# A change to a kernel

A Trainium2 kernel in raw Bass. Each change is traced through the code before it is run; then its result is given, and at the end why.

## The inputs

From the reference program:

~~~python
D_MODEL = 1024
BATCH = 1
SEQ = 1024
DEPTH = 1
DEC_BATCH = 1
DEC_SEQ = 32
PAST_LEN = 128
CHUNK = 64
D_MIX = D_MODEL
W_A = D_MIX // 2
W_B = D_MIX - W_A
LRU_BLOCKS = 8
LRU_BW = W_A // LRU_BLOCKS
CONV_W = 4
LRU_C = 8.0
H_B = 4
DK = W_B // H_B
DV = W_B // H_B
N_ADA = 6
PEER_HEADS = 8
N_KEYS = 128
N_EXPERTS = N_KEYS * N_KEYS
D_QUERY = 256
PEER_TOPK = 16
PEER_BLOCK = 128
EPS = 1e-6
OFF_XA = 0
OFF_GA = OFF_XA + W_A
OFF_Q = OFF_GA + W_A
OFF_K = OFF_Q + W_B
OFF_V = OFF_K + W_B
OFF_O = OFF_V + W_B
OFF_I = OFF_O + W_B
OFF_F = OFF_I + H_B
N_IN = OFF_F + H_B
kernel_name = 'hybrid_rglru_mlstm_peer_stream'
~~~

The reference program's inputs, by name, type and shape:

~~~text
x_prompt: float32 [1, 1024, 1024]
x_sample: float32 [1, 32, 1024]
c_prompt: float32 [1, 1024]
c_sample: float32 [1, 1024]
state_lru_h: float32 [1, 1, 512]
state_lru_conv: float32 [1, 1, 3, 512]
state_mlstm_C: float32 [1, 1, 4, 128, 128]
state_mlstm_n: float32 [1, 1, 4, 128]
state_mlstm_m: float32 [1, 1, 4]
norm1_w: float32 [1, 1024]
ada_w: float32 [1, 1024, 6144]
ada_b: float32 [1, 6144]
w_in: float32 [1, 1024, 3080]
b_in: float32 [1, 3080]
conv_w: float32 [1, 4, 512]
conv_b: float32 [1, 512]
lru_wr: float32 [1, 8, 64, 64]
lru_br: float32 [1, 512]
lru_wi: float32 [1, 8, 64, 64]
lru_bi: float32 [1, 512]
lru_lambda: float32 [1, 512]
mlstm_norm_w: float32 [1, 512]
w_out: float32 [1, 1024, 1024]
norm2_w: float32 [1, 1024]
peer_wq: float32 [1, 1024, 2048]
peer_k1: float32 [1, 128, 128]
peer_k2: float32 [1, 128, 128]
peer_u: float32 [1, 16384, 1024]
peer_v: float32 [1, 16384, 1024]
final_norm_w: float32 [1024]
~~~

## The kernel

This version passes the check below. Parts that the changes do not touch are left out, as marked.

~~~python
from contextlib import ExitStack
import concourse.bass as bass
from concourse import mybir
F32 = mybir.dt.float32
BF16 = mybir.dt.bfloat16
I32 = mybir.dt.int32
U32 = mybir.dt.uint32
ALU = mybir.AluOpType
ACT = mybir.ActivationFunctionType
AXX = mybir.AxisListType.X
P = 128
D = 1024
KD = D // P
SEQ, DEC = 1024, 32
T = SEQ + DEC
NT = SEQ // P + 1
# ... lines 17 to 19 left out
PAD = CONV_W - 1
LRU_C = 8.0
H_B = 4
DK = P
N_IN = 2 * W_A + 4 * W_B + 2 * H_B
HEADS, TOPK = 8, 16
GROUPS = P // DEC
S_STEPS = HEADS // GROUPS
# ... lines 28 to 34 stand in the diff
N_PRM = 162
ZG = [(0, 384), (384, 384), (768, 288)]
QT = T // 4
# ... lines 38 to 48 left out
ROUTE_AT = {1: -7, 2: 5, 3: 11, 4: 22, 5: 36, 6: 50, 7: 64, 8: 78, 9: 92, 10: 106, 11: 120,
            12: 133, 13: 146, 14: 159, 15: 172}
ROUTE_AT.update({m: 184 + 16 * (m - 16) for m in range(16, (NT - 1) * HEADS + S_STEPS)})
# ... lines 52 to 58 stand in the diff
        (1, 1, H_B), (1, 1, W_A), (1, 1, PAD, W_A), (1, 1, H_B, DK, DK), (1, 1, H_B, DK), (1, 1, H_B)]
def rows(t):
    return P if t < NT - 1 else DEC
ORDER = [NT - 1] + list(range(NT - 1))
def stream(t):
    return 0 if t < NT - 1 else 1
def build(nc, A, outs):
    with ExitStack() as ctx:
# ... lines 67 to 71 left out
        top_dram = nc.dram_tensor("top_dram", (H_B, T), F32, kind="Internal").ap()
        x1_dram = nc.dram_tensor("x1_dram", (T, D), F32, kind="Internal").ap()
        r_hT = sb("r_hT", [P, KD * T])
        r_qk = sb("r_qk", [P, NT * D])
        r_vo = sb("r_vo", [P, NT * (4 * 129 + 512)])
        r_yT = sb("r_yT", [P, KD * T])
        r_w = sb("r_w", [P, 12288])
# ... lines 79 to 84 left out
        kwj = sb("kwj", [P, P])
# ... lines 86 to 93 left out
        hT = r_hT[:, :].rearrange("p (k t) -> p k t", k=KD)
        xin = r_vo[:, 0:NT * D].rearrange("p (t d) -> p t d", t=NT)
        ada = [a.rearrange("p (k n) -> p k n", k=KD) for a in (
            r_qk[:, 0:4096], r_qk[:, 4096:8192], r_w[:, 4096:8192])]
        ada_half = [r_w[:, 8192 + i * 2048:10240 + i * 2048].rearrange("p (k n) -> p k n", k=4) for i in range(2)]
        abias = r_yT[0:2, 2048:4096].rearrange("p (b n) -> p b n", b=4)
        modrow = r_yT[0:2, 0:2048].rearrange("p (b n) -> p b n", b=4)
        acc = [r_yT[:, 7424 + s * 512:7936 + s * 512] for s in range(2)]
        late_bias, late_row = ([r_wq[:, a + i * 256:a + (i + 1) * 256] for i in range(2)] for a in (0, 512))
        sq_junk = r_yT[:, 5120:6144]
        wblk = r_w[:, 0:8192].rearrange("p (s k n) -> p s k n", s=8, k=KD)
        qk = r_qk[:, :].rearrange("p (t a h n) -> p t a h n", t=NT, a=2, h=H_B)
        y_rows = r_yT[:, 0:SEQ * FT].rearrange("p (t f n) -> p f t n", t=NT - 1, f=FT)
        y_last = r_yT[:, SEQ * FT:T * FT].rearrange("p (f n) -> p f n", f=FT)
        lru = [r_vo[:, i * XL:(i + 1) * XL] for i in range(8)] + [r_yT[:, 4 * T + i * XL:4 * T + (i + 1) * XL] for i in range(3)]
        xpad, ga, uu = lru[0:2], lru[2:4], lru[4:6]
        rr, ii, aa, dd, pp = lru[6], lru[7], lru[8], lru[9], lru[10]
        wv = r_w[:, 4096:8192].rearrange("p (k n) -> p k n", k=KD)
        wo = r_w[:, 8192:12288].rearrange("p (k n) -> p k n", k=KD)
        vext = r_vo[:, 0:NT * 516].rearrange("p (t h e) -> p t h e", t=NT, h=H_B)
        og = r_vo[:, NT * 516:NT * 1028].rearrange("p (t n) -> p t n", t=NT)
        ra = [r_yT[0:8, (4 + i) * T:(5 + i) * T] for i in range(4)]
# ... lines 116 to 122 stand in the diff
        xr = [hT[:, i:i + 2, 512:SEQ] for i in (4, 6)]
        a2b = r_wr[:, :]
        cst = r_wq[:, :].rearrange("p (b h e) -> p b h e", b=4, h=H_B)
        wout = r_w[:, 0:8192].rearrange("p (c k n) -> p c k n", c=2, k=KD)
# ... lines 127 to 134 stand in the diff
        def work(n):
            bat[0] += n
# ... lines 137 to 160 left out
        h2Ts = r_yT[:, SEQ * FT:SEQ * FT + KD * DEC].rearrange("p (k c) -> p k c", k=KD)
        qs = [r_wr[:, 3 * QC:3 * QC + HEADS * DEC], r_qs[:, :]]
        at = [0]
        def col(n):
            at[0] += n
            return prm[:, at[0] - n:at[0]]
# ... lines 167 to 206 left out
        ps = ctx.enter_context(nc.psum_tensor("ps", [P, 8, 512], F32))
# ... lines 208 to 220 left out
        z_mm, z_ev, lg_mm, lg_ev = (sem(n) for n in ("z_mm", "z_ev", "lg_mm", "lg_ev"))
# ... lines 222 to 227 left out
        k_tr, kw_ready, s_mm, d_exp, p_ready, c_mm, c_upd, n_mm, i_mm, n_ev, nd_done, h_ready, h_sq = (
            sem(n) for n in ("k_tr", "kw_ready", "s_mm", "d_exp", "p_ready", "c_mm", "c_upd",
                             "n_mm", "i_mm", "n_ev", "nd_done", "h_ready", "h_sq"))
        h_rt, y_ready, y_tr, y_ev = sem("h_rt"), sem("y_ready"), sem("y_tr"), sem("y_ev")
# ... lines 232 to 260 left out
            def link(self, ins):
                self.mark(ins)
                self.need()
# ... lines 264 to 267 left out
        def h2h(t, c):
            if t < NT - 1 and c == 0:
                return r_yT[:, t * 512:(t + 1) * 512]
            return r_vo[:, NT * 516 - 548:NT * 516 - 36] if c == 0 else og[:, t, :]
        def y_tile(t, k):
            if k >= FT:
                return og[:, t, (k - FT) * P:(k - FT) * P + rows(t)]
# ... lines 275 to 281 left out
            p = number(t, h) % HEADS
            return t - 1 if t and p == HEADS - 2 else HEADS - 1 if (t, p) == (NT - 2, HEADS - 1) else None
        def query_bank(m):
            return 4 if m else 6
        def turn_bank(t, j):
            return 7 if t else 7 - j
        def score_bank(m):
            return 5 if m else 7
        place, uses, last_use = [], [], []
        free = [(i - RING, i) for i in range(RING)]
        turns = [0] * PLACES
        for n in range(N_SLOTS):
            free += [(n - PLACES, RING + i) for i in range(PLACES - RING) if n == JOIN]
# ... lines 295 to 311 left out
        spans = {}
        for n, x in enumerate(slots):
            spans.setdefault((x[0], x[2] // 2), []).append(n)
# ... lines 315 to 327 left out
        lb = ["xa0", "ga0", "xa1", "G0", "ga1", "xa2", "q0", "G1", "ga2", "xa3", "q1", "G2", "ga3", "q2", "q3", "G3",
              "k0", "k1", "k2", "k3"]
        zblocks = [b for b in lb if b[0] != "G"]
        zcol = {"xa": 0, "ga": 4, "q": 8, "k": 12}
        def project_bank(t, c):
            return 3 if t else 6 + c
        VO, ZIF = 51, 45
        units = [(1, 1), (0, 0), (0, 1)] + [(i, 0) for i in range(1, NT)] + [(i, 1) for i in range(2, NT)]
        vo_bank = [(3, 6, 7, 2)[j % 4] for j in range(14)] + [7, 6, 7, 6]
        V_UNITS = 3 + NT - 1
        def evicted(i, n):
            return VO + units.index((i, n)) + 1
        def blk(b):
            return b[:-1], int(b[-1]), (zcol[b[:-1]] + int(b[-1]))
# ... lines 342 to 344 left out
        def _(sp):
            sp.dma_start(prm[:, 0:N_PRM], A["params"]).then_inc(ld_prm, 16)
            bias_rows = A["ada_b"][0].rearrange("(b n) -> b n", b=12)
            for t in range(NT):
                sp.dma_start(xin[0:rows(t), t, :], x_rows[t]).then_inc(ld_x[t // 3], 16)
            def load_block(b):
                sp.dma_start(ada[b], A["ada_w"][b].rearrange("p (k n) -> p k n", k=KD)).then_inc(ada_ld[b], 16)
            def load_halves(b):
                w = A["ada_w"][b].rearrange("p (k n) -> p k n", k=KD)
                for i in range(2):
                    if b == 4:
                        sp.wait_ge(ada_mm, 4)
                    elif b >= 5:
                        sp.wait_ge(half_done[i], b - 4)
                    sp.dma_start(ada_half[i], w[:, 4 * i:4 * i + 4, :]).then_inc(half_ld[i], 16)
            def load_z(i):
                if i >= 8:
                    sp.wait_ge(z_mm, 3 * (i - 7))
                elif i >= 4:
# ... lines 364 to 366 left out
            def halves_to(dst, src, done):
                for q in range(2):
                    sp.dma_start(dst[64 * q:64 * q + 64], src[256 * q:256 * q + 256].partition_broadcast(64)).then_inc(done, 16)
# ... lines 370 to 408 left out
            sp.wait_ge(z_mm, VO + V_UNITS)
# ... lines 410 to 413 left out
            def load_x(t):
# ... lines 415 to 418 left out
                sp.dma_start(xr[t % 2][0:rows(t)], x_rows[t].rearrange("t (c n) -> t c n", c=2)).then_inc(xr_ld[t % 2], 16)
            def store_x1(t):
                sp.wait_ge(x1_ready, t + 1)
                sp.dma_start(x1_dram[t * P:t * P + rows(t), :].rearrange("t (c n) -> t c n", c=2),
                             xr[t % 2][0:rows(t)]).then_inc(x1_st[t % 2], 16)
            sp.wait_ge(z_mm, VO + 2 * NT)
# ... lines 425 to 430 left out
            sp.wait_ge(c_upd, NT)
# ... lines 432 to 483 left out
        def _(pool):
# ... lines 485 to 500 left out
            pool.wait_ge(z_ev, ZIF)
# ... lines 502 to 506 left out
            pool.dma_start(cst[:, 2, :, 0:DK], A["state_mlstm_C"][0, 0].rearrange("h k v -> k h v")).then_inc(st_ld, 16)
            pool.dma_start(cst[:, 2, :, DK:DK + 1], A["state_mlstm_n"][0, 0].rearrange("h (k j) -> k h j", j=1),
                           allow_slow_non_contiguous=True).then_inc(st_ld, 16)
            def store(dst, src):
                n_out[0] += 16
                pool.dma_start(dst, src, allow_slow_non_contiguous=True).then_inc(out_st, 16)
# ... lines 513 to 517 left out
            def mod_rows(dst, c, s, n, done):
                src = mod_dram[s, c * D:(c + 1) * D].partition_broadcast(n)
                pool.dma_start(dst[0:n], src if dst is a2b else src.rearrange("p (c n) -> p c n", c=2)).then_inc(done, 16)
            def store_state(s, b):
                store(outs[4 + 5 * s][0, 0].rearrange("h k v -> k h v"), cst[:, b, :, 0:DK])
                store(outs[5 + 5 * s][0, 0].rearrange("h (k j) -> k h j", j=1), cst[:, b, :, DK:DK + 1])
# ... lines 524 to 532 left out
            def cut_future(i):
                r = rows(ORDER[i])
                pool.wait_ge(d_exp, i + 1)
                nc.gpsimd.affine_select(out=decay[0:r, :, 0:r], in_=decay[0:r, :, 0:r], compare_op=ALU.is_ge, fill=0.0, base=0,
# ... lines 537 to 539 left out
            pool.wait_ge(c_upd, 1)
# ... lines 541 to 543 left out
            pool.wait_ge(z_ev, VO + 2 * NT)
            for dst, c in ((g1p, 2), (a2b, 4), (sh2b, 3)):
                mod_rows(dst, c, 0, P, bcp_ld)
# ... lines 547 to 549 left out
            for n, (t, h, g, c, b, m) in enumerate(slots):
                i = place[n]
                if n == 0 or m != slots[n - 1][5]:
# ... lines 553 to 562 stand in the diff
                                        bass.IndirectOffsetOnAxis(gidx_t[:, t % 2, h, c:c + 1], 0)).then_inc(e_ld[i], 16)
            pool.wait_ge(out_st, n_out[0])
        @block.tensor
        def _(pe):
# ... lines 567 to 587 left out
            def turn_x(t):
                r = rows(t)
# ... lines 590 to 615 left out
            def z_bank():
                u = unit[0]
                unit[0] += 1
                if u >= 4:
                    pe.wait_ge(z_ev, u - 3)
# ... lines 621 to 670 left out
            def value_gate(j):
# ... lines 672 to 677 left out
                if prior:
                    pe.wait_ge(z_ev, VO + (3 if prior[-1] == 1 else prior[-1] + 1))
# ... lines 680 to 683 left out
                else:
                    pe.wait_ge(z_ev, 48 if bank == 3 else VO)
                if j == 0:
                    pe.wait_ge(vo_ld[1], 16)
                if i == 0:
                    pe.wait_ge(vo_ld[0], 32)
                    for k in range(KD):
                        for q in range(4):
                            m = nc.tensor.matmul(ps[32 * q:32 * q + 32, bank, 0:256], hT[:, k, SEQ:T],
# ... lines 693 to 706 left out
            def turn_keys(i):
                t = ORDER[i]
                r = rows(t)
# ... lines 710 to 714 left out
            def products(i):
                t = ORDER[i]
                r = rows(t)
                pe.wait_ge(kw_ready, i + 1)
# ... lines 719 to 727 stand in the diff
                    m = nc.tensor.matmul(dst, kw[0:r, h, :], vext[0:r, t, h, :], start=True, stop=True)
                m.then_inc(c_mm, 1)
            def heads(i):
                t = ORDER[i]
                r = rows(t)
                if i >= 1:
                    pe.wait_ge(n_ev, i)
                    pe.wait_ge(nd_done, i)
                else:
                    pe.wait_ge(z_ev, VO + 14)
                pe.wait_ge(p_ready, i + 1)
                for h in range(H_B):
# ... lines 740 to 748 stand in the diff
                    m = nc.tensor.matmul(dst, qk[:, t, 0, h, 0:r], cst[:, src, h, :], start=True, stop=True)
                m.then_inc(i_mm, 1)
            def turn_y(i):
                t = ORDER[i]
                r = rows(t)
                pe.wait_ge(y_ready, i + 1)
                if i >= 1:
                    pe.wait_ge(y_ev, i)
                for j in range(4):
                    m = nc.tensor.transpose(ps[:, 1, j * P:j * P + r], og[0:r, t, j * P:(j + 1) * P], ident[0:r, 0:r])
                m.then_inc(y_tr, 1)
            def project(t, c, ks=range(KD)):
                r = rows(t)
                if t == 0 and ks[0] == 0:
                    pe.wait_ge(wout_ld[c], 16)
                pe.wait_ge(y_ev, t + 2 if t < NT - 1 else 1)
                pe.wait_ge(z_ev, VO + 2 * NT)
                bank = project_bank(t, c)
                if t and ks[0] == 0:
                    pe.wait_ge(o_ev, 2 * t + c)
                if t == NT - 1:
                    for k in range(KD):
                        for j in range(4):
                            m = nc.tensor.matmul(ps[32 * j:32 * j + 32, bank, 0:256], y_tile(t, k),
                                                 wout[:, j // 2, k, 256 * (j % 2):256 * (j % 2) + 256],
                                                 start=k == 0, stop=k == KD - 1)
                    m.then_inc(o_mm, 2)
                    return
                for k in ks:
                    m = nc.tensor.matmul(ps[0:r, bank, :], y_tile(t, k), wout[:, c, k, :], start=k == 0, stop=k == KD - 1)
                if k == KD - 1:
                    m.then_inc(o_mm, 1)
            def turn(t, j, r):
                pe.wait_ge(h2_ready, t + 1)
                if t:
                    pe.wait_ge(h2_ev, t * 2 + j)
                if t == 2:
                    pe.wait_ge(s_ev, 1)
                if t >= 2:
                    pe.wait_ge(f_var, t - 1)
                for k in range(4):
                    m = nc.tensor.transpose(ps[:, turn_bank(t, j), k * P:k * P + r],
                                            h2h(t, j)[0:r, k * P:(k + 1) * P], ident[0:r, 0:r])
                m.then_inc(h2_tr, 1)
# ... lines 793 to 799 left out
            def query(t, h, p):
# ... lines 801 to 822 left out
            def scores(t, h):
                m = number(t, h)
                pe.wait_ge(q_sb, m + 2)
                pe.wait_ge(r_cp, m + 1)
                for c in range(2):
                    q = qts[:, c, :] if t < NT - 1 else qs[c][:, h * P:(h + 1) * P]
                    nc.tensor.matmul(ps[:, score_bank(m), c * P:(c + 1) * P], q, kTt[:, c, :], start=True, stop=True)
                for c in range(2):
                    mm = nc.tensor.matmul(ps[:, query_bank(m), 384:385], qsq[:, c, :], ones[:, 0:1], start=c == 0, stop=c == 1)
                mm.then_inc(r_mm, 1)
            def turn_places(m):
                pe.wait_ge(idx_x, m + 1)
                if m:
                    pe.wait_ge(gate_ready, m)
                for k in range(4):
                    mm = nc.tensor.matmul(ps[k * DEC:(k + 1) * DEC, 6, 16:32], sel32, xi[:, :, k:NG:4],
                                          start=True, stop=True)
                mm.then_inc(idx_t, 1)
            def turn_gates(m):
                pe.wait_ge(gate_x, m + 1)
                pe.wait_ge(idx_ready, m + 1)
                for k in range(4):
                    mm = nc.tensor.matmul(ps[k * DEC:(k + 1) * DEC, 6, 32:48], sel32, xg[:, :, k:NG:4],
                                          start=True, stop=True)
                mm.then_inc(gate_t2, 1)
# ... lines 848 to 853 left out
            def mix(s):
                t, h, q, _, _, _ = slots[s]
# ... lines 856 to 861 stand in the diff
                    mm = nc.tensor.matmul(ps[c * DEC:(c + 1) * DEC, q // 2, (q % 2) * QC:(q % 2 + 1) * QC], diag[:, s % 4, :],
# ... lines 863 to 871 left out
            pe.wait_ge(ld_nw, 32)
# ... lines 873 to 916 stand in the diff
                    if s - ROUTE_AT[m] == 0 and m < number(NT - 1, 0):
                        query(*tile_head(m), tile_head(m)[0] % 2)
# ... lines 919 to 922 left out
                mix(s)
# ... lines 924 to 931 stand in the diff
                    if s - ROUTE_AT[m] == 4:
                        scores(*tile_head(m))
                    if s - ROUTE_AT[m] == piece(m):
# ... lines 935 to 940 stand in the diff
                    sum_squares(t - 1, 4)
            sum_squares(NT - 1, 1)
        @block.scalar
        def _(act):
# ... lines 945 to 951 left out
            def squares(g):
                act.wait_ge(ld_x[g], 48)
                for t in range(3 * g, 3 * g + 3):
                    r = rows(t)
                    if t:
                        act.wait_ge(x_sq, t)
                    nc.scalar.activation(sq_junk[0:r], xin[0:r, t, :], ACT.Square, accum_out=ssq[0:r, t:t + 1]).then_inc(x_sq, 1)
# ... lines 959 to 962 left out
            def evict_x(t):
                r = rows(t)
# ... lines 965 to 988 left out
            def evac_z(b):
                nonlocal unit
                kind, j, cb = blk(b)
                if kind == "xa":
                    dst, off = xpad[j % 2], PAD
                    if j >= 2:
                        act.wait_ge(conv_done, j - 1)
                elif kind == "ga":
                    dst, off = ga[j % 2], 0
                    if j >= 2:
                        act.wait_ge(lru_y, 2 * (j - 1))
                else:
                    dst = qk[:, :, 0 if kind == "q" else 1, j, :]
                scale, bias = (DK ** -0.5, binq[:, j:j + 1]) if kind == "q" else (1.0, binT[:, cb:cb + 1])
                for c0, n in ZG:
# ... lines 1004 to 1014 left out
                    m.then_inc(z_ev, 1)
                    unit += 1
            def gates(f):
                if f:
                    act.wait_ge(lru_scan, f)
                for w, (dst, bias) in enumerate(((rr, hbr), (ii, hbi))):
                    for g in range(3):
                        v = f * 6 + w * 3 + g
                        act.wait_ge(lg_mm, v + 1)
                        nc.scalar.activation(dst[:, g * LG:(g + 1) * LG], ps[:, 4 + v % 3, 0:LG], ACT.Tanh, scale=0.5,
                                             bias=bias[:, f:f + 1]).then_inc(lg_ev, 1)
# ... lines 1026 to 1040 left out
            for b in lb:
# ... lines 1042 to 1045 left out
                if b == "k1":
# ... lines 1047 to 1051 left out
                    m.then_inc(z_ev, 3)
# ... lines 1053 to 1056 left out
            def open_gate(i):
                t = ORDER[i]
                r = rows(t)
                act.wait_ge(z_ev, evicted(i, 1))
                nc.scalar.activation(og[0:r, t, :], og[0:r, t, :], ACT.Tanh, scale=0.5).then_inc(og_t, 1)
# ... lines 1062 to 1068 left out
            def decay_exp(i):
                t = ORDER[i]
                r = rows(t)
# ... lines 1072 to 1076 left out
                for h in range(H_B):
                    m = nc.scalar.activation(decay[0:r, h, 0:r], top_b[0:r, h, t * P:t * P + r], ACT.Exp, scale=-1.0,
                                             bias=colT[0:r, t, 3, h:h + 1])
                m.then_inc(d_exp, 1)
            def numerators(i):
                r = rows(ORDER[i])
                act.wait_ge(i_mm, i + 1)
                if i >= 2:
                    act.wait_ge(h_ready, i - 1)
                nc.scalar.activation(nd[i % 2][0:r, 0:3, :], ps[0:r, 2, 0:387].rearrange("p (h e) -> p h e", h=3), ACT.Copy)
                nc.scalar.activation(nd[i % 2][0:r, 3, :], ps[0:r, 3, 0:129], ACT.Copy).then_inc(n_ev, 1)
            def head_norms(i):
                r = rows(ORDER[i])
                act.wait_ge(h_ready, i + 1)
# ... lines 1091 to 1097 stand in the diff
                act.wait_ge(h_sq, 4 * i + 4)
                nc.scalar.activation(ssqh[0:r, 4 * i:4 * i + 4], ssqh[0:r, 4 * i:4 * i + 4], ACT.Sqrt, scale=1.0 / DK,
                                     bias=epsc[0:r]).then_inc(h_rt, 1)
            def turned_y(i):
                t = ORDER[i]
                r = rows(t)
                act.wait_ge(y_tr, i + 1)
                nc.scalar.activation(og[:, t, :].rearrange("p (j t) -> p j t", j=4)[:, :, 0:r],
                                     ps[:, 1, :].rearrange("p (j t) -> p j t", j=4)[:, :, 0:r], ACT.Copy).then_inc(y_ev, 1)
            def x1_norm(t):
                r = rows(t)
                act.wait_ge(x1_ready, t + 1)
                nc.scalar.activation(junk[0:r], xr[t % 2][0:r], ACT.Square, accum_out=ssq2[0:r, t:t + 1]).then_inc(x1_sq, 1)
            def x1_root(t):
                r = rows(t)
                act.wait_ge(x1_sq, t + 1)
                nc.scalar.activation(ssq2[0:r, t:t + 1], ssq2[0:r, t:t + 1], ACT.Sqrt, scale=1.0 / D,
                                     bias=epsc[0:r]).then_inc(x1_rt, 1)
            def turned(t, j, p, r):
                act.wait_ge(h2_tr, t * 2 + (j + 1))
                nc.scalar.activation(h2T[p][:, 4 * j:4 * j + 4, 0:r],
                                     ps[:, turn_bank(t, j), :].rearrange("p (k t) -> p k t", k=4)[:, :, 0:r],
                                     ACT.Copy).then_inc(h2_ev, 1)
# ... lines 1121 to 1124 left out
            def query(t, h):
                m = number(t, h)
                act.wait_ge(q_mm, m + 1)
                act.wait_ge(r_mm, m + 1)
                q, sh = ps[:, query_bank(m), 0:256].rearrange("p (c t) -> p c t", c=2), sample_head(t, h)
                nc.scalar.activation(qts[:, :, :], q, ACT.Copy)
                if sh is not None:
                    for c in range(2):
                        nc.scalar.activation(qs[c].rearrange("p (h t) -> p h t", h=HEADS)[:, sh, :],
                                             ps[:, 4, 256 + c * DEC:256 + (c + 1) * DEC], ACT.Copy)
                nc.scalar.activation(qsq[:, :, :], q, ACT.Square).then_inc(q_sb, 1)
# ... lines 1136 to 1140 left out
            def norm(m):
                act.wait_ge(r_mm, m + 2)
                act.wait_ge(r_cp, m + 1)
                nc.scalar.activation(qrt, ps[:, query_bank(m), 384:385], ACT.Sqrt, scale=1.0 / DQ, bias=epsc).then_inc(q_rt, 1)
            def softmax(m):
                act.wait_ge(p_in, m + 1)
                nc.scalar.activation(pexp, sv, ACT.Exp, scale=qrs, bias=nsv0, accum_out=psm).then_inc(p_exp, 1)
            wch = Chain(act, w_step)
            def weight(s):
# ... lines 1150 to 1155 left out
                wch.mark(nc.scalar.activation(sq[:, i:i + 1], d, ACT.Square, scale=GELU_C ** 0.5 / TANH_K))
# ... lines 1157 to 1169 left out
            def copy_rows(b, c):
                act.wait_ge(x_rep, 2 * b + c + 1)
                if b >= 2 and c == 0:
                    act.wait_ge(dot_done, first[b - 1])
                if b == 1 and c == 0:
                    act.wait_ge(state_st, 32)
                    act.wait_ge(out_st, 16 * (N_STATE_STORES - 2))
                nc.scalar.activation(xrep[b % 2][:, c * 512:(c + 1) * 512], ps[:, 2, :], ACT.Copy).then_inc(x_copy, 1)
# ... lines 1178 to 1180 left out
                nc.scalar.activation(frs[:, 0:nq], frs[:, 0:nq], ACT.Sqrt).then_inc(f_rt, 1)
            act.sem_inc(q_sb, 1)
# ... lines 1183 to 1199 stand in the diff
                    open_gate(5)
                    open_gate(6)
# ... lines 1202 to 1226 stand in the diff
                t, j = slots[s][0], s - slots[s][0] * TILE_SLOTS
                weight(s)
                for c in range(2):
# ... lines 1230 to 1235 stand in the diff
                        x1_root(u)
                    if u == NT - 1 and s == at + 16:
                        turned_sample()
                for m in routes(s):
                    if s == ROUTE_AT[m] + 2 and m < number(NT - 1, 0):
                        query(*tile_head(m))
                    elif s == ROUTE_AT[m] + 2:
                        query_sample(m - number(NT - 1, 0))
                    if s - ROUTE_AT[m] == 6 and m > 1:
                        norm(m)
                    if s - ROUTE_AT[m] == (13 if m in FAST else 17):
                        softmax(m)
# ... lines 1248 to 1251 left out
                if t < NT - 2 and j in (TURN_AT[0] + 3, TURN_AT[1] + 3):
                    turned(t + 1, int(j > TURN_AT[0] + 3), (t + 1) % 2, P)
            final_root(NT - 1)
        @block.vector
        def _(dve):
# ... lines 1257 to 1261 left out
            link(V.tensor_scalar(ce, ce, 1.0, None, ALU.add))
# ... lines 1263 to 1295 left out
            def x_scale(g):
                c = slice(3 * g, 3 * g + 3)
                dve.wait_ge(x_sq, 3 * g + 3)
                V.tensor_scalar(ssq[:, c], ssq[:, c], 1.0 / D, EPS, ALU.mult, ALU.add).then_inc(x_var, 1)
# ... lines 1300 to 1309 left out
            def late_mod_row(b):
# ... lines 1311 to 1314 left out
                if b in (8, 9):
                    link(V.tensor_tensor(late_bias[b % 2], ps[:, 7, 0:256], late_bias[b % 2], ALU.add))
                    dve.wait_ge(n2_ld[b % 2], 32)
                    V.scalar_tensor_tensor(late_row[b % 2], late_bias[b % 2], 1.0, late_row[b % 2], ALU.add, ALU.mult).then_inc(mod_ev, 1)
                else:
                    V.tensor_tensor(late_row[b % 2], ps[:, 7, 0:256], late_bias[b % 2], ALU.add).then_inc(mod_ev, 1)
# ... lines 1321 to 1373 left out
            V.tensor_scalar(binq, binT[:, 8:12], DK ** -0.5, None, ALU.mult).then_inc(c8_ready, 1)
            def conv(f):
                x, u = xpad[f % 2], uu[f % 2][:, 0:UL]
                link(V.tensor_copy(x[:, PAD + SEQ:2 * PAD + SEQ], cv0[:, f, :]))
                dve.wait_ge(z_ev, 3 * (zblocks.index(f"xa{f}") + 1))
# ... lines 1379 to 1387 left out
            def inner(f):
                th, d, p, g = rr[:, 0:UL], dd[:, 0:UL], pp[:, 0:UL], ga[f % 2][:, 0:UL]
                dve.wait_ge(z_ev, 3 * (zblocks.index(f"ga{f}") + 1))
# ... lines 1391 to 1394 left out
                V.scalar_tensor_tensor(d, d, 1.0, th, ALU.add, ALU.mult).then_inc(lru_d3, 1)
            def outer(f):
# ... lines 1397 to 1404 left out
                V.tensor_tensor_scan(u[:, s0:UL], a[:, s0:UL], i[:, s0:UL], h0T[:, f:f + 1], ALU.mult, ALU.add).then_inc(lru_scan, 1)
# ... lines 1406 to 1426 left out
            def evict_unit(j):
# ... lines 1428 to 1430 left out
                dve.wait_ge(z_mm, VO + j + 1)
                if i == 0:
# ... lines 1433 to 1439 left out
                    m.then_inc(z_ev, 1)
# ... lines 1441 to 1446 left out
                V.tensor_tensor(vext[0:r, t, :, 0:DK] if n == 0 else og[0:r, t, :], z, b, ALU.add).then_inc(z_ev, 1)
# ... lines 1448 to 1466 left out
            dve.wait_ge(z_ev, VO)
# ... lines 1468 to 1509 left out
            def keys(i):
                t = ORDER[i]
                r = rows(t)
# ... lines 1513 to 1515 left out
                V.tensor_tensor(kw[0:r], ps[0:r, 0, :].rearrange("p (h d) -> p h d", h=H_B),
                                colT[0:r, t, 2, :].unsqueeze(2).broadcast_to([r, H_B, P]), ALU.mult).then_inc(kw_ready, 1)
            def weights(i):
                r = rows(ORDER[i])
# ... lines 1520 to 1523 left out
                V.tensor_tensor(prob[i % 2][0:r, :, 0:r], ps[0:r, 0, :].rearrange("p (h t) -> p h t", h=H_B)[:, :, 0:r],
                                decay[0:r, :, 0:r], ALU.mult).then_inc(p_ready, 1)
            def carry(i):
                t = ORDER[i]
                src, dst = (t % 2, (t + 1) % 2) if t < NT - 1 else (2, 1)
# ... lines 1529 to 1534 stand in the diff
                    dve.wait_ge(out_st, SAMPLE_STORES)
# ... lines 1536 to 1547 stand in the diff
                dve.wait_ge(n_ev, i + 1)
                dve.wait_ge(i_mm, i + 1)
# ... lines 1550 to 1573 stand in the diff
                r, bank, x = rows(t), project_bank(t, c), xr[t % 2]
                if c == 0:
                    if t == 0:
                        dve.wait_ge(bcp_ld, 48)
                    if t == NT - 1:
                        dve.wait_ge(bc_ld, 48)
                    dve.wait_ge(xr_ld[t % 2], 16 * (t // 2 + 1))
                dve.wait_ge(o_mm, 2 * t + c + 1)
                if t < NT - 1:
                    V.tensor_tensor(ptmp, ps[:, bank, :], g1p[:, c], ALU.mult).then_inc(o_ev, 1)
                else:
                    for q in range(2):
                        p, n = slice(64 * c + 32 * q, 64 * c + 32 * q + 32), slice(256 * q, 256 * q + 256)
                        m = V.tensor_tensor(ptmp[0:DEC, n], ps[p, bank, 0:256], g1p[p, c, n], ALU.mult)
                    m.then_inc(o_ev, 1)
                dve.wait_ge(o_ev, 2 * t + c + 1)
                last = V.tensor_tensor(x[0:r, c], x[0:r, c], ptmp[0:r], ALU.add)
                if c == 0:
                    link(last)
                else:
                    last.then_inc(x1_ready, 1)
            def scaled(t):
                r, x = rows(t), xr[t % 2]
                dve.wait_ge(x1_rt, t + 1)
                link(V.reciprocal(rstd2[0:r, t:t + 1], ssq2[0:r, t:t + 1]))
                for c in range(2):
                    last = V.scalar_tensor_tensor(h2h(t, c)[0:r], x[0:r, c], rstd2[0:r, t:t + 1], a2b[0:r, c * 512:(c + 1) * 512],
                                                  ALU.mult, ALU.mult)
                link(last)
                for c in range(2):
                    last = V.tensor_tensor(h2h(t, c)[0:r], h2h(t, c)[0:r], sh2b[0:r, c], ALU.add)
                last.then_inc(h2_ready, 1)
# ... lines 1606 to 1678 left out
            def gates(m):
                dve.wait_ge(p_exp, m + 1)
                link(V.reciprocal(prs, psm))
                if m:
                    dve.wait_ge(gate_t2, m)
                V.scalar_tensor_tensor(xg, pexp.unsqueeze(1).broadcast_to([P, QUADS, NG]), prs,
                                       jmk.unsqueeze(2).broadcast_to([P, QUADS, NG]), ALU.mult, ALU.mult).then_inc(gate_x, 1)
# ... lines 1686 to 1694 left out
            def final_sum(t, nq):
# ... lines 1696 to 1706 left out
                for i, a in enumerate(parts):
                    last = V.tensor_tensor(a, a, x1s[:, 2 * i:2 * i + n], ALU.add)
# ... lines 1709 to 1716 left out
            def final_variance(t, nq):
                dve.wait_ge(f_mm, t + 1)
                V.tensor_scalar(frs[:, 0:nq], ps[:, 7, 0:nq], 1.0 / D, EPS, ALU.mult, ALU.add).then_inc(f_var, 1)
# ... lines 1720 to 1738 left out
                experts()
# ... lines 1740 to 1764 stand in the diff
                    evict_unit(15 + 2 * i)
# ... lines 1766 to 1779 stand in the diff
                dot(s)
                for u, at in PROJECT_AT.items():
                    if s == at + (7 if u < NT - 1 else 8):
                        projected(u, 0)
                    if s == at + (14 if u < NT - 1 else 8):
                        projected(u, 1)
                    if s == at + (18 if u < NT - 1 else 12):
                        scaled(u)
# ... lines 1788 to 1795 left out
                for m in routes(s):
                    at = s - ROUTE_AT[m]
                    if m in FAST:
                        if at == 8:
                            best_scores(m)
                            best_places(m)
                        if at == 9:
                            next_scores()
                            next_places()
                        if at == 10:
                            best_sums(m)
                            sum_places()
                        if at == 11:
# ... lines 1809 to 1892 left out
~~~

## The check

Each version is built for the chip and then run in the instruction-level simulator with its race detector on. The run must end, and the outputs must be finite and agree with the reference within bounds. A version can fail by a data race, a semaphore race, a deadlock, NaN or inf, wrong values, a read of memory that it has not written, or a refusal by the build. The simulator fills memory that was never written with NaN and refuses most reads of bytes that still belong to an earlier tile.

## Change 1, to the kernel above

~~~diff
--- before.py
+++ after.py
@@ -28,7 +28,7 @@
 TILE_SLOTS = HEADS * TOPK
 RING = 6
 PLACES = 8
-JOIN = 108
+JOIN = 118
 N_SLOTS = (NT - 1) * TILE_SLOTS + S_STEPS * TOPK
 DQ = 256
 EPS = 1e-6
@@ -52,7 +52,10 @@
 PROJECT_AT = {t: 4 + 14 * (t - 1) for t in range(1, NT)}
 PROJECT_AT[NT - 1] = 104
 TURN_AT = (30, 38)
+PIECES = {0: (0, 0, 2), 1: (0, 2, 4), 2: (0, 4, 6), 3: (0, 6, 7), 4: (0, 7, 8),
+          7: (1, 0, 2), 8: (1, 2, 4), 9: (1, 4, 6), 10: (1, 6, 7), 11: (1, 7, 8)}
 GELU_C = 0.044715
+LAST_Y = {1: NT - 3, 3: NT - 2, 5: NT - 1}
 TANH_K = 0.7978845608028654
 LOG1P = [1.0 / k for k in range(3, 19, 2)]
 OUTS = [(1, SEQ, D), (1, DEC, D), (1, 1, W_A), (1, 1, PAD, W_A), (1, 1, H_B, DK, DK), (1, 1, H_B, DK),
@@ -116,7 +119,8 @@
         zif, fro, aro, mro = ra[0], ra[1][0:H_B], ra[2][0:H_B], ra[3][0:H_B]
         top_b = r_yT[:, 4 * T:8 * T].rearrange("p (h t) -> p h t", h=H_B)
         wst, nmr, wkr = (r_w[0:H_B, i * T:(i + 1) * T] for i in range(3))
-        hh, decay, kw = (r_hT[:, a:a + 512].rearrange("p (h t) -> p h t", h=H_B) for a in (0, 1024, 4192))
+        decay, kw = (r_hT[:, a:a + 512].rearrange("p (h t) -> p h t", h=H_B) for a in (1024, 4192))
+        hh = [r_hT[:, a:a + 512].rearrange("p (h t) -> p h t", h=H_B) for a in (0, 7 * T)]
         prob = [r_hT[:, a:a + 512].rearrange("p (h t) -> p h t", h=H_B) for a in (2080, 3136)]
         nd = [r_hT[:, a:a + 516].rearrange("p (h e) -> p h e", h=H_B) for a in (5248, 6304)]
         g1p, sh2b = (hT[:, i:i + 2, 512:SEQ] for i in (0, 2))
@@ -127,8 +131,8 @@
         wqs = [r_w[:, a:a + 2048].rearrange("p (w n) -> p w n", w=4) for a in (8192, 10240)] + [
             hT[:, 4 * i:4 * i + 4, 512 * a:512 * a + 512] for a in range(2) for i in range(2)] + [
             r_w[:, a:a + 2048].rearrange("p (w n) -> p w n", w=4) for a in (0, 2048)]
-        ring = [r_vo[:, 0:2048], r_qk[:, 4096:6144], r_qk[:, 6144:8192], r_vo[:, 2048:4096],
-                r_yT[:, 4352:6400], r_yT[:, 6400:8448], r_w[:, 4096:6144], r_w[:, 6144:8192]]
+        ring = [r_vo[:, 0:2048], r_yT[:, 4352:6400], r_yT[:, 6400:8448], r_qk[:, 4096:6144],
+                r_qk[:, 6144:8192], r_vo[:, 2048:4096], r_w[:, 4096:6144], r_w[:, 6144:8192]]
         h2T = [a.rearrange("p (k c) -> p k c", k=KD) for a in (r_qk[:, 8192:9216], r_wq[:, D:2 * D])]
         bt = r_qk[:, 0:4096]
         bat = [0]
@@ -553,10 +557,10 @@
                     pool.wait_ge(idx_ready, m + 1)
                 if uses[n] > 1:
                     pool.wait_ge(v_free, RING + last_use[n] + 1)
-                elif i < 4:
-                    pool.wait_ge(i_mm, (5, 7, 9, 9)[i])
+                elif i in (1, 2):
+                    pool.wait_ge(d_exp, NT)
                 elif i < RING:
-                    pool.wait_ge(d_exp, NT)
+                    pool.wait_ge(i_mm, (5, 0, 0, 7, 9, 9)[i])
                 else:
                     pool.wait_ge(o_mm, 2 * NT)
                 pool.indirect_dma_start(ring[i], None, table,
@@ -719,9 +723,13 @@
                 for h in range(H_B):
                     m = nc.tensor.matmul(ps[0:r, 0, h * P:h * P + r], qk[:, t, 1, h, 0:r], qk[:, t, 0, h, 0:r], start=True, stop=True)
                 m.then_inc(s_mm, 1)
-                if i >= 1:
+            def outer_products(i):
+                t = ORDER[i]
+                r = rows(t)
+                if i == 0:
+                    pe.wait_ge(kw_ready, 1)
+                else:
                     pe.wait_ge(c_upd, i)
-                if i >= 2:
                     pe.wait_ge(nd_done, i - 1)
                 for h in range(H_B):
                     dst = ps[:, 5, h * 129:h * 129 + 129] if h < 3 else ps[:, 4, 258:387]
@@ -740,9 +748,10 @@
                     dst = ps[0:r, 2, h * 129:h * 129 + 129] if h < 3 else ps[0:r, 3, 0:129]
                     m = nc.tensor.matmul(dst, prob[i % 2][0:r, h, 0:r], vext[0:r, t, h, :], start=True, stop=True)
                 m.then_inc(n_mm, 1)
-                pe.wait_ge(c_upd, i + 1)
                 if i == 0:
                     pe.wait_ge(st_ld, 32)
+                else:
+                    pe.wait_ge(c_upd, i)
                 src = t % 2 if t < NT - 1 else 2
                 for h in range(H_B):
                     dst = ps[0:r, 3, 129 + h * 129:258 + h * 129] if h < 2 else ps[0:r, 4, (h - 2) * 129:(h - 1) * 129]
@@ -856,6 +865,8 @@
                 pe.wait_ge(dg_ready, s + 1)
                 if t and s == t * TILE_SLOTS:
                     pe.wait_ge(acc_free, t)
+                if s == spans[0, 1][0]:
+                    pe.wait_ge(y_ev, NT)
                 row = ring[place[s]]
                 new, end = s == spans[t, q // 2][0], s == spans[t, q // 2][-1]
                 for c in range(4):
@@ -873,44 +884,42 @@
             pe.sem_inc(v_free, RING)
             turn_keys(0)
             products(0)
+            outer_products(0)
             for i in range(NT):
                 if i + 1 < NT:
                     turn_keys(i + 1)
                 if i < 2:
                     value_gate(14 + 2 * i)
-                if i == 3:
-                    project(0, 0)
-                if i == 7:
-                    turn_places(0)
+                if i in (3, 4):
+                    project(0, i - 3, range(4))
                 if i + 1 < NT:
                     products(i + 1)
                 if i < 2:
                     value_gate(15 + 2 * i)
-                if i == 3:
-                    project(0, 1)
+                if i == 6:
+                    turn(0, 0, P)
+                    turn(0, 1, P)
                 heads(i)
-                if i == 8:
-                    turn_gates(0)
+                if i + 1 < NT:
+                    outer_products(i + 1)
+                if i in (3, 4):
+                    project(0, i - 3, range(4, KD))
                 if i in (1, 2):
                     turn_y(i - 1)
-                if i >= 4:
-                    turn_y(i - 2)
-                if i == 4:
-                    turn(0, 0, P)
-                    turn(0, 1, P)
-                if i == 5:
+                if i >= 5:
+                    turn_y(i - 3)
+                if i == 6:
                     query(0, 0, 0)
-                if i == 6:
+                if i == 7:
                     scores(0, 0)
-            turn_y(NT - 2)
+            turn_places(0)
             pe.wait_ge(n_ev, NT)
             replicate(0, 0)
+            turn_gates(0)
             replicate(0, 1)
-            turn_y(NT - 1)
             pe.wait_ge(nd_done, NT)
             query(0, 1, 0)
             scores(0, 1)
-            pe.wait_ge(y_ev, NT)
             for s in range(N_SLOTS):
                 t, j = slots[s][0], s - slots[s][0] * TILE_SLOTS
                 for m in routes(s):
@@ -924,8 +933,9 @@
                 for u, at in PROJECT_AT.items():
                     if u == NT - 1 and s == at:
                         project(u, 0)
-                    elif u < NT - 1 and s - at in (1, 8):
-                        project(u, (s - at) // 7)
+                    elif u < NT - 1 and s - at in PIECES:
+                        c, a, b = PIECES[s - at]
+                        project(u, c, range(a, b))
                     if u == NT - 1 and s == at + 14:
                         turn_sample()
                 for m in routes(s):
@@ -935,6 +945,8 @@
                         turn_places(m)
                     if s - ROUTE_AT[m] == piece(m) + 5:
                         turn_gates(m)
+                if s in LAST_Y:
+                    turn_y(LAST_Y[s])
                 if t < NT - 2 and j in TURN_AT:
                     turn(t + 1, TURN_AT.index(j), P)
                 if t and j == 6:
@@ -1091,7 +1103,7 @@
                 for h in range(H_B):
                     if i or h:
                         act.wait_ge(h_sq, 4 * i + h)
-                    nc.scalar.activation(kwj[0:r], hh[0:r, h, :], ACT.Square,
+                    nc.scalar.activation(kwj[0:r], hh[i % 2][0:r, h, :], ACT.Square,
                                          accum_out=ssqh[0:r, 4 * i + h:4 * i + h + 1]).then_inc(h_sq, 1)
             def head_roots(i):
                 r = rows(ORDER[i])
@@ -1183,17 +1195,10 @@
             act.sem_inc(r_mm, 1)
             decay_exp(0)
             for i in range(NT):
-                if i == 7:
-                    norm(0)
                 if i in (2, 3):
                     turned_y(i - 2)
-                if i >= 5:
-                    turned_y(i - 3)
                 if i >= 1:
                     numerators(i - 1)
-                if i == 4:
-                    x1_norm(0)
-                    x1_root(0)
                 if i + 1 < NT:
                     decay_exp(i + 1)
                 if i == 1:
@@ -1202,25 +1207,34 @@
                 if i == 2:
                     open_gate(7)
                     open_gate(8)
+                if i >= 6:
+                    turned_y(i - 4)
+                if i == 6:
+                    turned(0, 0, 0, P)
+                    turned(0, 1, 0, P)
                 if i == 7:
-                    softmax(0)
-                if i >= 1:
+                    query(0, 0)
+                if i in (1, 2):
                     head_norms(i - 1)
                     head_roots(i - 1)
                 if i == 5:
-                    turned(0, 0, 0, P)
-                    turned(0, 1, 0, P)
-                if i == 6:
-                    query(0, 0)
+                    x1_norm(0)
+                    x1_root(0)
+                if i >= 4:
+                    head_norms(i - 2)
+                    head_roots(i - 2)
+                if i == 7:
+                    norm(0)
+            numerators(NT - 1)
+            softmax(0)
+            copy_rows(0, 0)
             copy_gates(0)
-            turned_y(NT - 3)
-            numerators(NT - 1)
-            copy_rows(0, 0)
             copy_rows(0, 1)
-            turned_y(NT - 2)
+            turned_y(NT - 4)
+            head_norms(NT - 2)
             head_norms(NT - 1)
+            head_roots(NT - 2)
             head_roots(NT - 1)
-            turned_y(NT - 1)
             query(0, 1)
             norm(1)
             for s in range(N_SLOTS):
@@ -1230,6 +1244,8 @@
                     for b in (build_at(s - 1 - c, False), build_at(s - 2 - 2 * c, True)):
                         if b:
                             copy_rows(b, c)
+                if s - 1 in LAST_Y:
+                    turned_y(LAST_Y[s - 1])
                 for u, at in PROJECT_AT.items():
                     if s == at + (15 if u < NT - 1 else 9):
                         x1_norm(u)
@@ -1529,6 +1545,7 @@
                 dve.wait_ge(c_mm, i + 1)
                 if i >= 1:
                     dve.wait_ge(i_mm, i)
+                    dve.wait_ge(c_upd, i)
                 else:
                     dve.wait_ge(st_ld, 32)
                 if i == 1:
@@ -1536,12 +1553,8 @@
                 for h in range(H_B):
                     add = ps[:, 5, h * 129:h * 129 + 129] if h < 3 else ps[:, 4, 258:387]
                     m = V.scalar_tensor_tensor(cst[:, dst, h, :], cst[:, src, h, :], wcb[:, t, h:h + 1], add, ALU.mult, ALU.add)
-                    if h < H_B - 1:
-                        link(m)
-                    else:
-                        m.then_inc(c_upd, 1)
-                        dve.wait_ge(c_upd, i + 1)
-            def mixed_heads(i):
+                m.then_inc(c_upd, 1)
+            def inter_heads(i):
                 t = ORDER[i]
                 r = rows(t)
                 n = nd[i % 2]
@@ -1550,24 +1563,25 @@
                 for h in range(H_B):
                     old = ps[0:r, 3, 129 + h * 129:258 + h * 129] if h < 2 else ps[0:r, 4, (h - 2) * 129:(h - 1) * 129]
                     m = V.scalar_tensor_tensor(n[0:r, h, :], old, colT[0:r, t, 0, h:h + 1], n[0:r, h, :], ALU.mult, ALU.add)
-                    if h < H_B - 1:
-                        link(m)
-                    else:
-                        m.then_inc(nd_done, 1)
-                        dve.wait_ge(nd_done, i + 1)
+                m.then_inc(nd_done, 1)
+            def mixed_heads(i):
+                t = ORDER[i]
+                r = rows(t)
+                n = nd[i % 2]
+                dve.wait_ge(nd_done, i + 1)
                 link(V.scalar_tensor_tensor(den[0:r], n[0:r, :, DK], -1.0, n[0:r, :, DK], ALU.mult, ALU.max))
                 link(V.tensor_tensor(den[0:r], den[0:r], colT[0:r, t, 1, :], ALU.max))
                 link(V.reciprocal(rden[0:r], den[0:r]))
-                V.tensor_tensor(hh[0:r], n[0:r, :, 0:DK],
+                V.tensor_tensor(hh[i % 2][0:r], n[0:r, :, 0:DK],
                                 rden[0:r].unsqueeze(2).broadcast_to([r, H_B, DK]), ALU.mult).then_inc(h_ready, 1)
-                dve.wait_ge(h_ready, i + 1)
             def gated(i):
                 t = ORDER[i]
                 r = rows(t)
                 dve.wait_ge(h_rt, i + 1)
+                dve.wait_ge(h_ready, i + 1)
                 link(V.reciprocal(rsth[0:r, 4 * i:4 * i + 4], ssqh[0:r, 4 * i:4 * i + 4]))
                 for h in range(H_B):
-                    m = V.scalar_tensor_tensor(og[0:r, t, h * P:(h + 1) * P], hh[0:r, h, :],
+                    m = V.scalar_tensor_tensor(og[0:r, t, h * P:(h + 1) * P], hh[i % 2][0:r, h, :],
                                                rsth[0:r, 4 * i + h:4 * i + h + 1], og[0:r, t, h * P:(h + 1) * P], ALU.mult, ALU.mult)
                 m.then_inc(y_ready, 1)
             def projected(t, c):
@@ -1740,25 +1754,28 @@
             keys(0)
             weights(0)
             for i in range(NT):
+                if i == 6:
+                    scaled(0)
+                if i >= 5:
+                    gated(i - 3)
                 if i + 1 < NT:
                     keys(i + 1)
-                if i == 7:
+                if i in (4, 5):
+                    projected(0, i - 4)
+                if i >= 1:
+                    inter_heads(i - 1)
+                if i == NT - 1:
                     route(0)
                 carry(i)
-                if i == 7:
+                if i == NT - 1:
                     copy_places(0)
-                if i == 4:
-                    projected(0, 1)
-                if i >= 4:
-                    gated(i - 2)
+                    gates(0)
                 if i >= 1:
                     mixed_heads(i - 1)
                 if i < 2:
                     evict_unit(14 + 2 * i)
                 if i + 1 < NT:
                     weights(i + 1)
-                if i == 7:
-                    gates(0)
                 if i in (1, 2):
                     gated(i - 1)
                 if i < 2:
@@ -1766,14 +1783,12 @@
                 if i < 3:
                     gate_out(3 + 2 * i)
                     gate_out(4 + 2 * i)
-                if i == 3:
-                    projected(0, 0)
-                if i == 4:
-                    scaled(0)
                 if i == 6:
                     V.tensor_scalar(jmk, jm, 0.5 / TANH_K, None, ALU.mult)
+            inter_heads(NT - 1)
+            mixed_heads(NT - 1)
+            gated(NT - 3)
             gated(NT - 2)
-            mixed_heads(NT - 1)
             gated(NT - 1)
             for s in range(N_SLOTS):
                 t, j = slots[s][0], s - slots[s][0] * TILE_SLOTS
~~~

### Trace

1. The diff in order.
- `JOIN` 108 to 118: schedule of the last two ring places.
- `PIECES` and `LAST_Y` are new: schedules for projection and `turn_y`.
- `hh` becomes two buffers, r_hT 0:512 and 7392:7904.
- `ring` is permuted, and Pool's first-use waits are permuted with it.
- The outer products (banks 5 and 4, `c_mm`) move from `products` to `outer_products`.
- `heads` waits `c_upd` >= i in place of i+1.
- `mix` gains a `y_ev` wait.
- The PE, ACT and DVE loops are reordered.
- `carry` loses its inner links, and `mixed_heads` is split into `inter_heads` and `mixed_heads`.

2. Ring places.
- Place 0 is r_vo 0:2048, vext tiles 0 to 3, i=1..4. Its wait is `i_mm` 5. `outer_products(4)` is issued after heads(3) and before heads(4), so `i_mm` 5 covers it.
- Places 1 and 2 are r_yT 4352:8448, inside `top_b` (4224:8448), with wait `d_exp` 9.
- Place 3 is r_qk 4096:6144, tiles 4 and 5, i=5 and 6, wait 7.
- Places 4 and 5 reach tile 7, i=8, wait 9.
- The tuple (5,0,0,7,9,9) matches every place.

3. hh[1]. T=1056, so 7392:7904 is hT[:,7,0:512]. `xr[1]` starts at column 512 and nd[1] ends at 6820, so neither overlaps. One `wqs` view, hT[:,4:8,0:512], does overlap, and the lines that load it are left out. Nothing is concluded from that.

4. Does a cycle of waits form at the tail? At i=8 DVE runs gated(5), inter_heads(7), route(0), carry(8), copy_places(0), gates(0), mixed_heads(7). heads(8) on PE needs `n_ev` 8, `nd_done` 8, `p_ready` 9 and `c_upd` 8, all from before copy_places. `turn_y(5)` needs gated(5), which stands first. `turn_places(0)` then follows. On ACT, `numerators(8)` needs `h_ready` 7, from mixed_heads(6) at DVE i=7, and `softmax(0)` follows it. The tail runs through.

5. Tile 0. `project(0,1,range(4,8))` at PE i=4 feeds `projected(0,1)` at DVE i=5. x1_root(0) at ACT i=5 then feeds scaled(0) at DVE i=6, and turn(0,*) at PE i=6 waits `h2_ready` 1. No cycle. The group left open in bank 6 (then 7) spans heads(3) (then heads(4)), which write only banks 2, 3 and 4.

6. In the loop over `i`, bank 4 has two users. The inter products of heads(i) for h=2,3 write `ps[0:r, 4, ...]` columns 0:258. The outer product h=3 writes `ps[:, 4, 258:387]`. DVE reads the first in `inter_heads(i)` and the second in `carry(i)`. The Trainium skill's PSUM page says that a TensorE write and a VectorE read in one bank and quadrant collide even at disjoint columns, so waits must order them by bank.

7. Is carry(i) ordered with heads(i)? Before the change, heads waited `c_upd` >= i+1 before the inter products, so carry(i) had finished reading bank 4. The new line is `pe.wait_ge(c_upd, i)`, which covers carry(i-1) only. Take i=4.
- PE heads(4) waits `n_ev` 4, `nd_done` 4, `p_ready` 5 and `c_upd` 4.
- `nd_done` 4 is inter_heads(3), which DVE runs immediately before carry(4).
- carry(4) waits `c_mm` 5, `i_mm` 4 and `c_upd` 4. None of these concerns the inter products of heads(4).
- The PE write to bank 4 columns 0:258 and the DVE read of bank 4 columns 258:387 therefore have no order in either direction. For i=0 the same holds: heads(0) waits only `st_ld` there.

8. Is outer_products(i+1) ordered with inter_heads(i)? Formerly the outer product of i+1 was issued before heads(i), so `i_mm` i+1 covered it. Now it follows heads(i) and waits `c_upd` i+1 and `nd_done` i. For i=4 that is `c_upd` 5 (carry(4)) and `nd_done` 4 (inter_heads(3)). inter_heads(4) would give `nd_done` 5, and it starts in DVE iteration 5 after `n_ev` 5 and `i_mm` 5. While DVE reads bank 4 columns 0:258, PE may write columns 258:387 of that bank. This is a second pair that no wait orders, and it repeats for i=0..7.

9. Could the check ignore disjoint columns? The untouched code guards banks rather than bytes. `numerators` waits `i_mm` although `n_mm` would cover its columns of bank 3. `turn_gates` waits `idx_ready` before writing other columns of bank 6. The waits of `numerators` and `turn_gates` fit a bank-level rule, and the check counts a bank conflict as a data race.

10. DVE links. carry reads the cst written by the previous carry, and `dve.wait_ge(c_upd, i)` was added for that. The four heads touch disjoint slices. `mixed_heads` waits `nd_done` i+1 before reading nd. These close.

11. hh across the loop. mixed_heads(i-1) runs in iteration i, and gated(i-3) precedes it from i=5, so each buffer is freed in time: gated(5) before mixed_heads(7). After the loop the order is inter_heads(8), mixed_heads(8), gated(6), gated(7), gated(8). mixed_heads(8) writes hh[0], and gated(6) then reads hh[6%2] = hh[0]. It still needed the heads of i=6.
- On ACT, head_norms(6) precedes numerators(8), so `ssqh` for i=6 is right.
- gated(6) multiplies tile ORDER[6]=5 by the heads of tile 7, all 128 rows. The result is finite and wrong on every schedule.
- The `link` on the `rsth` reciprocal stands between the write and the read, so this is a wrong value rather than an unordered access.

12. LAST_Y. turn_y(6), (7) and (8) run at s=1, 3 and 5, and turned_y at s=2, 4 and 6. The projection of tile 7 needs `y_ev` 9 at s=89, later than that. The slot `spans[0, 1][0]` comes from lines left out.

13. Weighing. Two faults stand: the bank 4 accesses with no order between PE and DVE, present from the first heads on, and the overwritten hh[0] that spoils tile 5 at the end. The race is met during the run, and the values would be compared only afterwards. The forecast is a data race on PSUM bank 4, with wrong values next if the detector lets disjoint columns pass.

Verdict before the run: it fails with a data race (chance of passing: 3 in 100).

### Result

The version failed with a data race.

~~~text
PsumBankConflict: PSUM bank conflict (core 0): PE WRITE(ps) and the earlier DVE READ(ps) both use PSUM bank 4, partitions 0-31, and nothing orders them: the earlier instruction is DVE instruction #423 and engine PE is only synchronized with DVE instructions through #419.
Prior Instruction I-28335 : DVE TensorScalarPtr out=[dt.float32@r_wq_set+903:[[2064, 128], [1, 129]]] in=[dt.float32@r_wq_set+1419:[[2064, 128], [1, 129]], dt.float32@prm_set+475:[[552, 128], [1, 1]], dt.float32@ps_set+2306:[[4096, 128], [1, 129]]] op0=AluOpType.mult reverse0=False op1=AluOpType.add reverse1=False apply_transpose=False is_tensor_scalar_addr=False is_scalar_tensor_tensor=True is_tensor_tensor_scan=False negate_second_output=False  update:S[c_upd]++1
Current Instruction I-6019 :  PE Matmult out=[dt.float32@ps_set+2048:[[4096, 32], [1, 129]]] in=[dt.float32@r_wq_set+1290:[[2064, 128], [1, 129]], dt.float32@r_qk_set+8448:[[9216, 128], [1, 32]]] start_tensor_calc=True stop_tensor_calc=True tile_size=(128, 32) tile_position=(0, 0) 
~~~

## Trying a fix

Step 7 found it: the DVE read at `ps` offset 2306 is bank 4 column 258 in `carry`; the PE write at 2048 is column 0 in `heads(0)`. Order outer products, `carry`, then inter products. Steps 8 and 11 name two further faults, mended too.

~~~diff
--- before.py
+++ after.py
@@ -751,6 +751,5 @@
                 if i == 0:
                     pe.wait_ge(st_ld, 32)
-                else:
-                    pe.wait_ge(c_upd, i)
+                pe.wait_ge(c_upd, i + 1)
                 src = t % 2 if t < NT - 1 else 2
                 for h in range(H_B):
@@ -900,7 +899,7 @@
                     turn(0, 0, P)
                     turn(0, 1, P)
-                heads(i)
                 if i + 1 < NT:
                     outer_products(i + 1)
+                heads(i)
                 if i in (3, 4):
                     project(0, i - 3, range(4, KD))
@@ -1787,6 +1786,6 @@
                     V.tensor_scalar(jmk, jm, 0.5 / TANH_K, None, ALU.mult)
             inter_heads(NT - 1)
+            gated(NT - 3)
             mixed_heads(NT - 1)
-            gated(NT - 3)
             gated(NT - 2)
             gated(NT - 1)
~~~

`c_upd` i+1 puts `carry(i)` before the inter products. With `outer_products(i + 1)` ahead of `heads(i)`, `i_mm` i+1 covers it for `inter_heads(i)`. `gated(6)` reads `hh[0]` before its overwrite, and `head_roots(6)` needs nothing later. The printed waits show no cycle. Risks remain in left-out lines: the load over `hT[:,4:8,0:512]` may reach `hh[1]` before `gated(7)` reads it, and `spans[0, 1][0]` may come too early. Chance of passing: 66 in 100.

The patched version passed the check.

The run confirms the patch on this check; it was not run on a chip. It cures the fault with banks unchanged: outer products, `carry` and inter products of a tile now follow one another. The try is wrong to count step 8 as a further fault, as the hindsight shows. The `c_upd` line alone supplies the order that the message misses, and moving `outer_products` ahead of `heads(i)` is more order than bank 4 needs; a patch without that move was not run. Given up are the later `outer_products` and the overlap of `carry(i)` with the inter products. Moving the h=3 outer product off bank 4 is another place, given a free bank. The `gated(NT - 3)` swap was not tested alone.

## Why change 1 failed

Two engines in one PSUM bank and quadrant need an order between them, whatever the columns. The rule comes from the message and from the Trainium skill's PSUM page. In the passing kernel `pe.wait_ge(c_upd, i + 1)` before the inter products supplied that order, and the outer products issued ahead of `heads(i)` were covered by its `i_mm`.

A chip would be harmed if the accesses overlap. The page measured TensorE writes against VectorE reads at disjoint columns raising `PSUM_COLLISION`, with colliding reads mostly wrong. This kernel on a chip: not run.

The trace in hindsight. Step 7 decided it, down to the i=0 case that the message names. Steps 8 and 12 hold something false. Step 12 puts tile 7's projection "at s=89", but `PROJECT_AT[7]` is 88 and `PIECES` starts at 0, so it is s=88. `y_ev` 9 still comes earlier.

The result settles step 9's doubt: columns 0:129 against 258:387 of one bank do conflict. Step 8's second pair, `outer_products(i+1)` against `inter_heads(i)`, was not reported, and the step is false in saying that no wait orders it. For i=0..6, DVE runs `keys(i+2)` before `inter_heads(i)`, and PE issues `turn_keys(i+2)` after `outer_products(i+1)`. The wait of `keys` on `turn_keys` stands in left-out lines; it is inferred from the read of bank 0 in `keys`. For i=7, `norm(0)` on ACT waits for `scores(0, 0)`, which PE issues after `outer_products(8)`, and `numerators(7)` follows `norm(0)`; its `n_ev` 8 is what `inter_heads(7)` waits for. Step 11's overwritten hh[0] was not reached by a report. The printed lines support it, and the patched version lacks it because `gated(NT - 3)` now precedes `mixed_heads(NT - 1)`. Steps 3 and 12 left points open on left-out lines; the patched version's pass shows no fault there.

To carry over. When a wait such as `c_upd` is relaxed so that engines can overlap, list every PSUM bank that both engines touch, other columns included, and for each pair that shares a quadrant find the wait, or the chain of waits through other engines, that still orders it.
